# A change to a kernel

A Trainium2 kernel in raw Bass. Each change is traced through the code before it is run; then its result is given, and at the end why.

## The inputs

From the reference program:

~~~python
D_MODEL = 1024
BATCH = 1
SEQ = 256
DEPTH = 2
CHUNK = 64
Q_BLOCK = 128
HEAD_DIM = 64
NEG_INF = -1e30
LN_EPS = 1e-5
RMS_EPS = 1e-6
MLA_HEADS = 8
MLA_Q_RANK = 384
MLA_KV_RANK = 256
MLA_NOPE = 64
MLA_ROPE = 32
MLA_V = 64
ROPE_THETA = 10000.0
SWA_HEADS = 8
SWA_KV_HEADS = 2
SWA_WINDOW = 128
SWA_LEFT_CHUNKS = SWA_WINDOW // CHUNK
FOX_HEADS = 8
CK_HEADS = 8
CK_LEFT_CHUNKS = 8
REL_MAX = 256
REL_TABLE = REL_MAX + CHUNK
D_FF = -(-8 * D_MODEL // (3 * 256)) * 256
DEEPNORM_ALPHA = (2 * DEPTH) ** 0.25
DEEPNORM_BETA = (8 * DEPTH) ** -0.25
AB_SPLITS = (MLA_Q_RANK, MLA_KV_RANK, MLA_ROPE, SWA_HEADS * HEAD_DIM, SWA_KV_HEADS * HEAD_DIM, SWA_KV_HEADS * HEAD_DIM)
CD_SPLITS = (FOX_HEADS * HEAD_DIM,) * 3 + (FOX_HEADS,) + (CK_HEADS * HEAD_DIM,) * 3
AB_MIX = MLA_HEADS * MLA_V + SWA_HEADS * HEAD_DIM
CD_MIX = (FOX_HEADS + CK_HEADS) * HEAD_DIM
DEPTH_2 = 1
HEAD_DIM_2 = 128
MOBA_HEADS = 6
MOBA_BLOCK = 256
MOBA_TOPK = 3
MOBA_QCHUNK = 32
GMLP_GROUPS = 6
def setup_inputs(seed=0):
    out = dict(first_inputs(seed))
    for name, value in second_inputs(seed + 1).items():
        if name != "x":
            out[name + "_2"] = value
    return out
def setup_inputs(seed=0):
    import zlib
    import numpy as np
    out = dict(_drawn_inputs(seed))
    spreads = {}
    factors = {'ab_q_norm': 8.0,
     'ab_kv_norm': 8.0,
     'ab_sinks': 8.0,
     'cd_rel_bias': 7.386,
     'mem_norm_g_2': 8.0,
     'gmlp_ln_g_2': 5.837,
     'b_spatial_2': 4.113}
    for name, (base, spread) in spreads.items():
        noise = np.random.default_rng([zlib.crc32(name.encode()), seed]).standard_normal(out[name].shape)
        drawn = base * np.exp(spread * noise) if base else spread * noise
        out[name] = jnp.asarray(drawn.astype(out[name].dtype))
    for name, factor in factors.items():
        out[name] = (out[name] * factor).astype(out[name].dtype)
    return out
~~~

## The kernel

This version passes the check below. Parts that the changes do not touch are left out, as marked.

~~~python
from collections import namedtuple
from contextlib import ExitStack
import numpy as np
import concourse.bass as bass
from concourse import mybir
F32 = mybir.dt.float32
F32R = mybir.dt.float32r
ACT = mybir.ActivationFunctionType
ALU = mybir.AluOpType
P = 128
TT = 2
S = TT * P
D = 1024
CH = 64
MASKED = -1e30
HALF_D = D // 2
MLA_H, MLA_NOPE, MLA_ROPE, MLA_V = 8, 64, 32, 64
MLA_D = MLA_NOPE + MLA_ROPE
Q_RANK, KV_RANK = 384, 256
SWA_H, SWA_KV, HD = 8, 2, 64
FOX_H = CK_H = 8
AB_W = Q_RANK + KV_RANK + MLA_ROPE + SWA_H * HD + 2 * SWA_KV * HD
CD_W = 3 * FOX_H * HD + FOX_H + 3 * CK_H * HD
FF = 2816
ALPHA = 4 ** 0.25
LN_EPS, RMS_EPS = 1e-5, 1e-6
REL, REL_PITCH = 320, 384
MOBA_H, XA_H, HD2 = 6, 4, 128
AW, BW, CW = MOBA_H * HD2, 6 * 128, XA_H * HD2
ROT2 = 16
NS = 4
SLOT = 1024
LEAD = NS - 1
Gemm = namedtuple("Gemm", "name kc kp n steps c0 u0")
def plan_gemms():
    table = [("ab_in", 8, 2, 480, 3), ("uq", 3, 3, 256, 3), ("ukv", 2, 2, 512, 2), ("mem_k", 8, 2, 512, 1),
             ("mem_v", 8, 2, 512, 1), ("ab_out", 8, 1, 1024, 1), ("up0", 8, 2, 512, 11), ("down0", 22, 1, 1024, 1),
             ("cd_in", 8, 2, 440, 7), ("cd_out", 8, 1, 1024, 1), ("up1", 8, 2, 512, 11), ("down1", 22, 1, 1024, 1),
             ("in_a", 8, 2, 512, 6), ("in_b", 8, 2, 512, 4), ("in_b_end", 8, 4, 256, 1), ("in_c", 8, 2, 512, 2),
             ("gate_a", 8, 2, 512, 2), ("branch_a", 6, 2, 512, 2), ("gate_b", 8, 2, 512, 2),
             ("branch_b", 6, 2, 512, 2), ("gate_c", 8, 2, 512, 2), ("branch_c", 4, 1, 1024, 1),
# ... lines 42 to 48 left out
GEMMS, CHUNKS = plan_gemms()
WIDE = [g.name for g in GEMMS.values() if g.n == D]
WIDTH = [g.kp * g.n for g in GEMMS.values() for _ in range(g.steps * g.kc // g.kp)]
def plan_turns():
    table = [("x0", 8), ("mem", 8), ("cq", 3), ("ckv", 2), ("o0a", 4), ("o0b", 4), ("f0", 8), ("h0", 22), ("x1", 8),
             ("o1a", 4), ("o1b", 4), ("f1", 8), ("h1", 22), ("x2", 8), ("a", 6), ("b", 6), ("c", 4), ("y", 8)]
    plan, at = {}, 0
    for name, kc in table:
        plan[name] = (kc, at)
        at += kc // 2 if name[0] == "h" else TT * -(-kc // 4)
    return plan
TURNS = plan_turns()
def turned_at(names, t, k):
    if isinstance(names, tuple):
        return turned_at(names[k // 4], t, k % 4)
    name = names
    kc, g0 = TURNS[name]
    return g0 + 1 + (k // 2 if name[0] == "h" else t * -(-kc // 4) + k // 4)
AFTER_NORM = ("up0", "cd_in", "up1", "in_a")
POOL_CHUNKS = {GEMMS[name].c0 + 2 + m: 2 * n + m + 1 for n, name in enumerate(AFTER_NORM) for m in range(2)}
STREAMS = {"l0": (0, 16), "l1": (16, 32), "moba": (32, 38), "xa": (38, 42)}
L1_SLOTS = {8: 0, 9: 1, 10: 2, 11: 3, 13: 4, 14: 5, 17: 6, 18: 7, 20: 8, 21: 9, 22: 10, 25: 11, 26: 12, 27: 13}
def paired(h):
    return h < 8 or 16 <= h < 32
def turns_of(h):
    return sum(1 for m in range(h + 1) if not (paired(m) and m % 2))
def qk_buffer(h):
    return (h // 2 if paired(h) else h) % 2
def last_user(h):
    first = h - h % 2 if paired(h) else h
    return max([m for m in range(first) if qk_buffer(m) == qk_buffer(h)], default=-1)
MEM_K, MEM_V, TAB = 0, 1024, 2048
PROJ0, Q0, K0, V0, O0 = 5120, 8000, 9536, 11072, 12096
PROJ1, O1, CUM = 5120, 11280, 13328
A2, B2 = 2048, 8192
ARENA = 14144
def view(base, offset, dims):
    return bass.AP(tensor=base.tensor, offset=base.offset + offset, ap=[base.ap[0]] + [list(d) for d in dims])
def plus(value, i, per_turn):
    return value if i is None else value + i * per_turn
def build_program(nc, d, out):
    with ExitStack() as ctx:
        def sb(name, shape, dt=F32):
            return ctx.enter_context(nc.sbuf_tensor(name, shape, dt))
        def sem(name):
            return ctx.enter_context(nc.semaphore(name))
        stage = sb("stage", [P, NS, SLOT])
        w_hi = sb("w_hi", [P, NS, SLOT], F32R)
        w_lo = sb("w_lo", [P, NS, SLOT], F32R)
        xt_hi = sb("xt_hi", [P, 8, S], F32R)
        xt_lo = sb("xt_lo", [P, 8, S], F32R)
# ... lines 100 to 102 left out
        arena = sb("arena", [P, ARENA])
# ... lines 104 to 118 left out
        eps = sb("eps", [P, 2])
        rms_st = sb("rms_st", [P, 5, 3, 2])
        ln_st = sb("ln_st", [P, 5, 32])
        soft = sb("soft", [P, 4, 5, 2])
        psum = ctx.enter_context(nc.psum_tensor("psum", [P, 8, 512], F32))
        TURN_BANKS = {"cq": (2, 3), "ckv": (2, 3), "o0a": (0, 1), "o1a": (0, 1)}
        QK_BANK, LOGIT_BANK, PT_BANK, O_BANK = 4, 5, 6, 7
        def turn_bank(name, g):
            return psum[:, TURN_BANKS.get(name, (4, 5))[g % 2], :]
        def turn_parts(name, tiles):
            kc, g0 = TURNS[name]
            per = -(-kc // 4)
            return [(g0 + t * per + q, t, 4 * q, min(4, kc - 4 * q)) for t in tiles for q in range(per)]
        staged = [sem(f"staged{s}") for s in range(NS)]
        hi_done, lo_done = sem("hi_done"), sem("lo_done")
        pool_lo = sem("pool_lo")
        chunk_used = sem("chunk_used")
        half_done = sem("half_done")
        acc_free = [sem("acc_free0"), sem("acc_free1")]
        turned, turn_hi, turn_lo = sem("turned"), sem("turn_hi"), sem("turn_lo")
        qk_turned, qk_copied = sem("qk_turned"), sem("qk_copied")
        logits_ready, max_ready, exp_ready = sem("logits_ready"), sem("max_ready"), sem("exp_ready")
        p_turned, p_copied = sem("p_turned"), sem("p_copied")
        pv_ready, head_done = sem("pv_ready"), sem("head_done")
        silu_ready = sem("silu_ready")
        ln_var, ln_sd, x_ready = sem("ln_var"), sem("ln_sd"), sem("x_ready")
        rms_sd, rms_done = sem("rms_sd"), sem("rms_done")
        act_step, dve_step, pool_step = sem("act_step"), sem("dve_step"), sem("pool_step")
        constants_set = sem("constants_set")
        mla_ready, moba_ready = sem("mla_ready"), sem("moba_ready")
        f_abs, f_ln, log_f_ready, cum_ready, cum_copied = (sem("f_abs"), sem("f_ln"), sem("log_f_ready"),
                                                           sem("cum_ready"), sem("cum_copied"))
        rel_ready, wsp_ready = sem("rel_ready"), sem("wsp_ready")
        key_twice = sem("key_twice")
        vn_ready, mixed, gated_b = sem("vn_ready"), sem("mixed"), sem("gated_b")
        y_ready, stored, final_sum = sem("y_ready"), sem("stored"), sem("final_sum")
        loads = ["x0", "x1", "ident", "mem_g", "mem", "gains", "rope", "swa", "masks", "heads", "ln0", "ln1", "ln2",
                 "ln3",
                 "rel", "cum", "sel", "norm_g", "gmlp_g", "final_g", "wsp", "bsp"]
        loaded = {n: sem(f"loaded_{n}") for n in loads}
        def cols(at, width):
            return arena[:, at:at + width]
        def region(at, width):
            return arena[:, at:at + TT * width].rearrange("p (t n) -> p t n", t=TT)
# ... lines 163 to 169 left out
        rel_raw = arena[:, PROJ0:PROJ0 + 8 * 384].rearrange("p (h n) -> p h n", h=8)
        cum_tri = region(CUM, S)
        twice_k = row_g[:, 0:TT * SWA_KV * 2 * HD].rearrange("p (t g n) -> p t g n", t=TT, g=SWA_KV)
        a2 = region(A2, 4 * AW)
# ... lines 174 to 180 left out
        SWA_AT = Q_RANK + KV_RANK + MLA_ROPE
        SWA_GROUP = (2 + SWA_H // SWA_KV) * HD
        FOX_AT = FOX_H
        CK_AT = FOX_AT + 3 * FOX_H * HD
        def pair_columns(h):
            return [h // 2 * 6 * HD + (2 * n + h % 2) * HD for n in range(3)]
# ... lines 187 to 214 left out
            return Head(HD2, HD2 ** -0.5, cut(c2, h * HD2, HD2), cut(mem_k, h * HD2, HD2), cut(mem_v, h * HD2, HD2),
                        None, True, cut(c2, h * HD2, HD2), cut(c2, CW + h * HD2, HD2), None, None)
        def to_turn(h):
            hd = head_of(h)
            if not paired(h):
                return [hd.q(0), hd.q(1), hd.k(0), hd.k(1)]
            both = lambda m: view(m, 0, [[1, 2 * HD]])
            keys = [twice_k[:, t, h // 4, :] if h < 8 else both(hd.k(t)) for t in range(TT)]
            return [both(hd.q(t)) for t in range(TT)] + keys
        def keys0(hd):
            return S if hd.full else P
        def read(name, steps):
            u = GEMMS[name].u0 + steps - 1
            return acc_free[u % 2], TT * (u // 2 + 1)
        def chunk_lo(c):
            return (pool_lo, POOL_CHUNKS[c]) if c in POOL_CHUNKS else (lo_done, c + 1)
        block = ctx.enter_context(nc.Block())
        @block.sync
        def _(sp):
            def load_x(t):
                sp.dma_start(x[:, t, :], d["x"][t * P:(t + 1) * P, :]).then_inc(loaded[f"x{t}"], 16)
            load_x(0)
            sp.dma_start(ident[:, :], d["ident"]).then_inc(loaded["ident"], 16)
            def load_chunk(g, n, i=None):
                c = g.c0 + n
                s, w = c % NS, WIDTH[c]
                if c >= NS or i is not None:
                    sp.wait_ge(lo_done, plus(c - NS + 1, i, NS))
                src = d["w_" + g.name]
                src = src[n] if i is None else src[bass.ds(i * NS + n, 1), :, :].rearrange("a p n -> (a p) n")
                sp.dma_start(stage[:, s, 0:w], src).then_inc(staged[s], 16)
            for g in GEMMS.values():
                chunks = g.steps * g.kc // g.kp
                n = 0
                while g.c0 + n < NS and n < chunks:
                    load_chunk(g, n)
                    n += 1
                    if g.c0 + n == 2:
                        load_x(1)
                turns = (chunks - n) // NS
                if turns >= 2:
                    with sp.Fori(0, turns) as i:
                        for m in range(NS):
                            load_chunk(g, n + m, i)
                    n += turns * NS
                for m in range(n, chunks):
                    load_chunk(g, m)
            for t in range(TT):
                for j in range(2):
                    cut = slice(j * 512, (j + 1) * 512)
                    sp.wait_ge(rms_done, 9 + 2 * t + j)
                    sp.dma_start(out[t * P:(t + 1) * P, cut], a2_out(t)[:, cut]).then_inc(stored, 16)
            sp.wait_ge(stored, 16 * 2 * TT)
        @block.gpsimd
        def _(pool):
            def load(name, dst, src):
                pool.dma_start(dst, src).then_inc(loaded[name], 16)
            def row(src, n):
                return bass.AP(tensor=src.tensor, offset=src.offset, ap=[[0, P], [1, n]])
            pool.memset(no_mask[:, :], 0.0).then_inc(constants_set, 1)
            pool.wait_ge(hi_done, 2)
            load("mem_g", row_g[:, :], row(d["mem_norm_g"], D))
            load("mem", mem_x, d["mem"].rearrange("(t p) n -> p t n", t=TT))
            load("gains", gains, row(d["gains"], Q_RANK + KV_RANK))
            load("heads", head_par[:, :, :].rearrange("p a h -> p (a h)"), row(d["head_par"], 16))
            pool.wait_ge(hi_done, 2 * NS)
            load("swa", table, d["swa"])
            load("rope", rope[:, :, :, :], d["rope"])
            pool.wait_ge(hi_done, 3 * NS)
            load("masks", masks[:, :, :], d["masks"])
            load("ln0", ln_par[:, :, :].rearrange("p a n -> p (a n)"),
                 bass.AP(tensor=d["ln"].tensor, offset=0, ap=[[0, P], [1, 2 * D]]))
            load("bsp", bsp[:, :], d["bsp"])
            load("norm_g", norm_g[:, :], d["norm_g"])
            load("wsp", wsp[:, :, :], d["wsp"])
            pool.wait_ge(loaded["wsp"], 16)
            pool.affine_select(out=wsp[:, :, :], in_=wsp[:, :, :], compare_op=ALU.is_ge, fill=0.0, base=0,
                               pattern=[[0, 6], [1, P]], channel_multiplier=-1).then_inc(wsp_ready, 1)
            pool.wait_ge(qk_turned, SWA_H // 2)
            load("sel", row_g[0:8, :], d["sel"])
            def split_two(name):
                for c in (GEMMS[name].c0 + 2, GEMMS[name].c0 + 3):
                    s, w = c % NS, WIDTH[c]
                    pool.wait_ge(hi_done, c + 1)
                    pool.tensor_tensor(w_lo[:, s, 0:w], stage[:, s, 0:w], w_hi[:, s, 0:w].bitcast(F32), ALU.subtract
                                       ).then_inc(pool_lo, 1)
            split_two(AFTER_NORM[0])
            pool.wait_ge(head_done, STREAMS["l0"][1])
            rel = d["rel"]
            for at, keys in ((0, P), (P, S)):
                load("rel", rel_raw[:, :, at:at + keys],
                     bass.AP(tensor=rel.tensor, offset=0, ap=[[1, P], [REL_PITCH, CK_H], [1, keys]]))
            pool.wait_ge(loaded["rel"], 32)
            for at, keys in ((0, P), (P, S)):
                last = pool.tensor_scalar(table[:, :, at:at + keys],
                                          view(rel_raw[:, 0, 0:1], at + keys - 1, [[384, CK_H], [-1, keys]]),
                                          HD ** 0.5, None, ALU.mult)
            last.then_inc(pool_step, 1)
            pool.wait_ge(pool_step, 1)
            pool.memset(table[0:CH, :, CH:P], MASKED).then_inc(rel_ready, 1)
            pool.memset(table[0:CH, :, P + S - CH:P + S], MASKED).then_inc(rel_ready, 1)
            load("cum", cum_tri, d["cum"])
            for k in range(1, 4):
                pool.wait_ge(x_ready, 2 * TT * k)
                load(f"ln{k}", ln_par[:, :, :].rearrange("p a n -> p (a n)"),
                     bass.AP(tensor=d["ln"].tensor, offset=2 * D * k, ap=[[0, P], [1, 2 * D]]))
                split_two(AFTER_NORM[k])
            pool.wait_ge(logits_ready, STREAMS["l1"][1])
            load("gmlp_g", row_g[:, 0:BW], row(d["gmlp_g"], BW))
            pool.wait_ge(vn_ready, 1)
            load("final_g", row_g[:, :], row(d["final_g"], D))
        @block.tensor
        def _(pe):
            def turn(name, src, ready, tiles=range(TT)):
                for part in turn_parts(name, tiles):
                    turn_part(part, name, src, ready)
            def turn_tile(name, src, t, ready, count):
                for q, part in enumerate(turn_parts(name, [t])):
                    turn_part(part, name, tile_of(src), [(ready, count + q)])
            def turn_part(part, name, src, ready):
                g, t, k0, w = part
                for s, v in ready:
                    pe.wait_ge(s, v)
                if g >= 2:
                    pe.wait_ge(turn_lo, g - 1)
                for k in range(w):
                    last = pe.transpose(turn_bank(name, g)[:, k * P:(k + 1) * P], src(k0 + k, t), ident[:, :])
                last.then_inc(turned, 1)
            def step(g, j, hi, lo, k0=0, turned_by=None, between=None, i=None, per_turn=0, second=None):
# ... lines 344 to 346 left out
                for tiles in passes:
# ... lines 348 to 351 left out
                    for m in range(cps):
                        n = j * cps + m
                        c = g.c0 + n
                        s = c % NS
                        if i is not None:
                            pe.wait_ge(lo_done, plus(c + 1, i, per_turn * cps))
                        for kk in range(g.kp):
                            k = m * g.kp + kk
                            wh, wl = w_hi[:, s, kk * g.n:(kk + 1) * g.n], w_lo[:, s, kk * g.n:(kk + 1) * g.n]
                            for t in tiles:
                                turn_of = turned_by is not None and j == 0 and turned_at(turned_by, t, k)
                                acc = psum[:, 2 * pair + t, 0:g.n]
                                ah, al = hi[:, k0 + k, t * P:(t + 1) * P], lo[:, k0 + k, t * P:(t + 1) * P]
                                if i is None:
                                    pe.wait_ge(hi_done, c + 1)
                                if turn_of:
                                    pe.wait_ge(turn_hi, turn_of)
                                pe.matmul(acc, ah, wh, start=(k == 0), stop=False)
                                if i is None:
                                    pe.wait_ge(*chunk_lo(c))
                                pe.matmul(acc, ah, wl, start=False, stop=False)
                                if turn_of:
# ... lines 374 to 379 left out
            def gemm(name, hi, lo, k0=0, turned_by=None, between=None, second=None):
                g = GEMMS[name]
                for j in range(g.steps):
                    step(g, j, hi, lo, k0, turned_by, between, second=second if j == 0 else None)
            def wide(name, hi, lo, turned_by, k0=0, between=None, head=0, second=None):
# ... lines 385 to 394 left out
                def products(k, t, halves):
# ... lines 396 to 399 left out
                    for a, w in ((ah, w_hi), (ah, w_lo), (al, w_hi)):
                        if w is w_lo:
                            pe.wait_ge(lo_done, c + 1)
                        elif a is ah:
                            pe.wait_ge(hi_done, c + 1)
                            pe.wait_ge(turn_hi, turn_of)
                        else:
# ... lines 407 to 451 left out
                def turn_step(j, i=None):
                    u = g.u0 + j
                    pe.wait_ge(acc_free[u % 2], plus(2 * (u // 2 + 1), i, 2))
                    pe.wait_ge(turn_lo, plus(g0 + j - 1, i, 2))
                    for k in range(2):
                        for t in range(TT):
                            last = pe.transpose(turn_bank(name, g0 + j)[:, (k * TT + t) * P:(k * TT + t + 1) * P],
                                                h_tile[:, j % 2, t, k * P:(k + 1) * P], ident[:, :])
                    last.then_inc(turned, 1)
                cps = g.kc // g.kp
                def one(j, i=None):
                    between = {j * cps + 1: lambda: turn_step(j - 1, i)} if j else None
                    step(g, j, xt_hi, xt_lo, 0, f"f{layer}", between, i, 2, None if j else second)
# ... lines 465 to 471 left out
            def slot(stream, s):
                lo_h, hi_h = STREAMS[stream]
                h = lo_h + s
                if lo_h <= h < hi_h and not (paired(h) and h % 2):
# ... lines 476 to 478 left out
                    if 16 <= h < 32:
                        pe.wait_ge(*read("cd_in", -(-(FOX_AT + pair_columns(h - 16)[2]) // GEMMS["cd_in"].n)))
                    if h == 0 or h == 2:
                        pe.wait_ge(*read("ab_in", 2 if h == 0 else 3))
# ... lines 483 to 490 left out
                if lo_h <= h < hi_h:
# ... lines 492 to 495 left out
                    if 16 <= h < 32:
                        pe.wait_ge(*read("cd_in", -(-(FOX_AT + pair_columns(h - 16)[2] + HD) // GEMMS["cd_in"].n)))
                    dv = hd.v(0).shape[-1]
                    for t in range(TT):
# ... lines 500 to 539 left out
            def slots(stream, *numbers):
                return lambda: [slot(stream, s) for s in numbers]
            tile_of = lambda m, at=0: (lambda k, t: m[:, t, at + k * P:at + (k + 1) * P])
            pe.wait_ge(loaded["ident"], 16)
            def heads_banks(name):
                pe.wait_ge(turn_lo, TURNS[name][1])
            def turn_queries():
                pe.wait_ge(*read("ab_in", 2))
                turn("cq", tile_of(proj0), [(rms_done, 4)])
# ... lines 549 to 559 left out
            def first_results(name, src, heads, free):
                pe.wait_ge(*free)
                turn(name, tile_of(src), [(head_done, heads)])
# ... lines 563 to 565 left out
            def after_norm(name, k):
                return lambda t: turn_tile(name, x, t, x_ready, 4 * k + 2 * t + 1)
            def last_results(name, src, stream, s):
                slots(stream, *s)()
                turn(name, tile_of(src, 4 * P), [(head_done, STREAMS[stream][1])])
# ... lines 571 to 576 left out
            def cumulate():
                pe.wait_ge(log_f_ready, 1)
                pe.wait_ge(loaded["cum"], 16)
                for t in range(TT):
                    last = pe.matmul(psum[0:FOX_H, O_BANK, 0:S], log_f[:, 3, t, :], cum_tri[:, t, :],
                                     start=(t == 0), stop=(t == TT - 1))
                last.then_inc(cum_ready, 1)
# ... lines 584 to 594 left out
            def moba_first():
                heads_banks("a")
                pe.wait_ge(moba_ready, 1)
                pe.wait_ge(*read("in_a", 6))
                slot("moba", 0)
            gemm("in_b", xt_hi, xt_lo, 0, None, {2: moba_first, **{2 + s: slots("moba", s) for s in range(1, 9)}})
            gemm("in_b_end", xt_hi, xt_lo)
            def mix(groups):
                for g in groups:
                    if g == 0:
                        pe.wait_ge(vn_ready, 1)
                        pe.wait_ge(wsp_ready, 1)
                    if g >= 2:
                        pe.wait_ge(gated_b, g - 1)
                    pe.matmul(psum[:, PT_BANK + g % 2, 0:S].rearrange("p (t n) -> p t n", t=TT), wsp[:, g, :],
                              b2[:, :, BW + g * P:BW + (g + 1) * P], start=True, stop=True).then_inc(mixed, 1)
# ... lines 611 to 614 left out
            def xa_first():
                pe.wait_ge(*read("in_c", 2))
                heads_banks("b")
                pe.wait_ge(gated_b, 6)
                slot("xa", 0)
# ... lines 620 to 631 left out
        def _(act):
            done = {"chunks": 0, "steps": 0, "due": 0}
            def settle(ins):
                done["steps"] += 1
                ins.then_inc(act_step, 1)
                act.wait_ge(act_step, done["steps"])
            def split_hi(c, i=None, per_turn=0):
                s, w = c % NS, WIDTH[c]
                act.wait_ge(staged[s], plus(16 * (c // NS + 1), i, 16 * per_turn // NS))
                if c >= NS or i is not None:
                    act.wait_ge(chunk_used, plus(c - NS + 1, i, per_turn))
                act.copy(w_hi[:, s, 0:w], stage[:, s, 0:w]).then_inc(hi_done, 1)
            def split_to(c):
                while done["chunks"] < min(c, CHUNKS):
                    split_hi(done["chunks"])
                    done["chunks"] += 1
            def gemm(name, evacuate=None, between=None, after=()):
                g = GEMMS[name]
                cps = g.kc // g.kp
                for j in range(g.steps):
                    for n in range(j * cps, (j + 1) * cps):
                        done["due"] = g.c0 + n + 1 + LEAD
                        if evacuate is not None and n == (j + 1) * cps - 1:
                            for s, v in after if j == 0 else ():
                                act.wait_ge(s, v)
                            pair = (g.u0 + j) % 2
                            act.wait_ge(chunk_used, g.c0 + n + 1)
                            for t in range(TT):
                                evacuate(j, t, psum[:, 2 * pair + t, :]).then_inc(acc_free[pair], 1)
# ... lines 661 to 663 left out
            def turn(name, hi, k0=0, tiles=range(TT)):
                for part in turn_parts(name, tiles):
                    turn_part(part, name, hi, k0)
            def turn_part(part, name, hi=xt_hi, k0=0):
                g, t, k, w = part
                act.wait_ge(turned, g + 1)
                act.copy(hi[:, k0 + k:k0 + k + w, t * P:(t + 1) * P],
                         turn_bank(name, g)[:, 0:w * P].rearrange("p (k n) -> p k n", k=w)).then_inc(turn_hi, 1)
            def turn_scaled(part, name="x2"):
                g, t, k, w = part
                act.wait_ge(loaded["norm_g"], 16)
                act.wait_ge(turned, g + 1)
                for n in range(w):
                    last = act.activation(xt_hi[:, k + n, t * P:(t + 1) * P], turn_bank(name, g)[:, n * P:(n + 1) * P],
                                          ACT.Copy, scale=norm_g[:, k + n:k + n + 1])
                last.then_inc(turn_hi, 1)
            def turn_hidden(layer, j, dst, i=None):
                name = f"h{layer}"
                g = TURNS[name][1] + j
                act.wait_ge(turned, plus(g + 1, i, 2))
                act.copy(dst, turn_bank(name, g).rearrange("p (k n) -> p k n", k=2)).then_inc(turn_hi, 1)
            def wide(name, between=None):
                g = GEMMS[name]
                for k in range(g.kc):
                    done["due"] = min(g.c0 + k + 1 + LEAD, g.c0 + g.kc)
                    if between and k in between:
                        between[k]()
                    split_to(done["due"])
# ... lines 692 to 715 left out
            def slots(stream, *numbers):
                return lambda: [slot(stream, s) for s in numbers]
            def rms(k, src, junk, n, ready, tiles=range(TT)):
                for t in tiles:
                    for s, v in ready(t) if callable(ready) else ready:
                        act.wait_ge(s, v)
                    settle(act.activation(junk, src(t), ACT.Square, accum_out=rms_st[:, k, 0, t:t + 1]))
                    act.activation(rms_st[:, k, 1, t:t + 1], rms_st[:, k, 0, t:t + 1], ACT.Sqrt, scale=1.0 / n,
                                   bias=eps[:, 1:2]).then_inc(rms_sd, 1)
            def deviation(k, t, which_eps=0):
                act.wait_ge(ln_var, TT * k + t + 1)
                act.activation(ln_st[:, k, 28 + t:29 + t], ln_st[:, k, 25 + 2 * t:26 + 2 * t], ACT.Sqrt,
                               bias=eps[:, which_eps:which_eps + 1]).then_inc(ln_sd, 1)
            def norm_and_turn(k, name):
                end = done["chunks"]
                act.preload_act_table(ACT.Sqrt)
                deviation(k, 0)
                split_to(end + LEAD)
                first, last = turn_parts(name, [0])
                turn_part(first, name)
                split_to(end + NS)
                turn_part(last, name)
                deviation(k, 1)
                turn(name, xt_hi, 0, [1])
            def copy_to(dst):
                return lambda j, t, acc: act.copy(*dst(j, t, acc))
            def up(layer):
# ... lines 743 to 745 left out
                def one(j, i=None):
# ... lines 747 to 755 left out
                    pair = (g.u0 + j) % 2
                    act.wait_ge(chunk_used, plus(g.c0 + (j + 1) * cps, i, 2 * cps))
                    for t in range(TT):
                        act.activation(u_tile[:, j % 2, t, :], psum[:, 2 * pair + t, 0:256], ACT.Silu
# ... lines 760 to 768 left out
            def down(layer):
                wide(f"down{layer}", {1: lambda: turn_hidden(layer, 10, ht_hi[:, 20:22, :])})
# ... lines 771 to 774 left out
            def memory_norm():
                act.wait_ge(constants_set, 3)
                rms(0, lambda t: mem_x[:, t, :], arena[:, Q0:Q0 + D], D, [(loaded["mem"], 16)])
            def low_rank_norms():
                rms(1, lambda t: proj0[:, t, 0:Q_RANK], arena[:, K0:K0 + Q_RANK], Q_RANK, [read("ab_in", 2)])
                rms(2, lambda t: proj0[:, t, Q_RANK:Q_RANK + KV_RANK], arena[:, K0:K0 + KV_RANK], KV_RANK, [])
            def first_slot():
                act.wait_ge(loaded["heads"], 16)
                slot("l0", 0)
# ... lines 784 to 790 left out
            def split_kv(j, t, acc):
                kv = acc.rearrange("p (h n) -> p h n", h=4)
                settle(act.copy(k0[:, t, 4 * j:4 * j + 4, 0:MLA_NOPE], kv[:, :, 0:MLA_NOPE]))
                return act.copy(v0[:, t, 4 * j:4 * j + 4, :], kv[:, :, MLA_NOPE:])
# ... lines 795 to 806 left out
            def log_sigmoid():
                act.wait_ge(f_abs, 1)
                settle(act.activation(log_f[:, 2, :, :], log_f[:, 1, :, :], ACT.Exp, scale=-1.0))
                act.activation(log_f[:, 1, :, :], log_f[:, 2, :, :], ACT.Ln, bias=1.0).then_inc(f_ln, 1)
# ... lines 811 to 834 left out
            def pieces(dst, gate_from):
                def evacuate(j, t, acc, n=512):
                    at = j * 512
                    cut = min(max(gate_from - at, 0), n)
                    if 0 < cut < n:
                        settle(act.activation(dst[:, t, at:at + cut], acc[:, 0:cut], ACT.Copy, scale=root(t)))
                    if cut < n:
                        return act.activation(dst[:, t, at + cut:at + n], acc[:, cut:n], ACT.Silu,
                                              scale=root(t))
                    return act.activation(dst[:, t, at:at + n], acc[:, 0:n], ACT.Copy, scale=root(t))
                return evacuate
# ... lines 846 to 850 left out
            def gate(j, t, acc):
                return act.activation(sig[:, t, j * 512:(j + 1) * 512], acc, ACT.Sigmoid, scale=root(t))
# ... lines 853 to 876 left out
        def _(dve):
            done = {"chunks": 0, "steps": 0}
            def settle(ins):
                done["steps"] += 1
                ins.then_inc(dve_step, 1)
                dve.wait_ge(dve_step, done["steps"])
            def split_lo(c, i=None, per_turn=0):
                s, w = c % NS, WIDTH[c]
                dve.wait_ge(hi_done, plus(c + 1, i, per_turn))
                dve.tensor_tensor(w_lo[:, s, 0:w], stage[:, s, 0:w], w_hi[:, s, 0:w].bitcast(F32), ALU.subtract
                                  ).then_inc(lo_done, 1)
            def split_to(c):
                while done["chunks"] < min(c, CHUNKS):
                    split_lo(done["chunks"])
                    done["chunks"] += 1
            def gemm(name, evacuate=None, between=None):
                g = GEMMS[name]
                cps = g.kc // g.kp
                for j in range(g.steps):
                    for n in range(j * cps, (j + 1) * cps):
                        if evacuate is not None and n == (j + 1) * cps - 1:
                            u = g.u0 + j
                            dve.wait_ge(chunk_used, g.c0 + n + 1)
                            for t in range(TT):
                                evacuate(j, t, psum[:, 2 * (u % 2) + t, 0:g.n], acc_free[u % 2],
# ... lines 902 to 905 left out
            def turn(name, hi, lo, k0=0, tiles=range(TT)):
                for part in turn_parts(name, tiles):
                    turn_part(part, hi, lo, k0, name)
            def turn_part(part, hi, lo, k0, name):
                g, t, k, w = part
                dst = (slice(None), slice(k0 + k, k0 + k + w), slice(t * P, (t + 1) * P))
                dve.wait_ge(turn_hi, g + 1)
                if name == "x2":
                    for n in range(w):
                        dst = (slice(None), k + n, slice(t * P, (t + 1) * P))
                        last = dve.scalar_tensor_tensor(lo[dst], turn_bank(name, g)[:, n * P:(n + 1) * P],
                                                        norm_g[:, k + n:k + n + 1], hi[dst].bitcast(F32),
                                                        ALU.mult, ALU.subtract)
                    last.then_inc(turn_lo, 1)
                    return
                dve.tensor_tensor(lo[dst], turn_bank(name, g)[:, 0:w * P].rearrange("p (k n) -> p k n", k=w),
                                  hi[dst].bitcast(F32), ALU.subtract).then_inc(turn_lo, 1)
            def turn_hidden(layer, j, at, i=None):
                name = f"h{layer}"
                g = TURNS[name][1] + j
                dve.wait_ge(turn_hi, plus(g + 1, i, 2))
                dve.tensor_tensor(ht_lo[:, at, :], turn_bank(name, g).rearrange("p (k n) -> p k n", k=2),
                                  ht_hi[:, at, :].bitcast(F32), ALU.subtract).then_inc(turn_lo, 1)
            def wide(name, between=None):
                g = GEMMS[name]
                for k in range(g.kc):
                    if between and k in between:
                        between[k]()
                    split_to(min(g.c0 + k + 1 + LEAD, g.c0 + g.kc))
            def halves(name, t, evacuate):
                g = GEMMS[name]
                for j in range(2):
                    if (t, j) == (1, 1):
                        dve.wait_ge(chunk_used, g.c0 + g.kc)
                    else:
                        dve.wait_ge(half_done, 3 * WIDE.index(name) + 2 * t + j + 1)
                    u = g.u0 + j
                    evacuate(j, t, psum[:, 2 * (u % 2) + t, :], acc_free[u % 2], 2 * (u // 2) + t + 1)
# ... lines 944 to 994 left out
            def slots(stream, *numbers):
                return lambda: [slot(stream, s) for s in numbers]
            def rms(k, src, dst, gain, tiles=range(TT)):
                for t in tiles:
                    dve.wait_ge(rms_sd, TT * k + t + 1)
                    settle(dve.reciprocal(rms_st[:, k, 2, t:t + 1], rms_st[:, k, 1, t:t + 1]))
                    dve.scalar_tensor_tensor(dst(t), src(t), rms_st[:, k, 2, t:t + 1], gain, ALU.mult, ALU.mult
                                             ).then_inc(rms_done, 1)
            def statistics(k, t, n, part):
                return dve.bn_stats(ln_st[:, k, 12 * t + 6 * n:12 * t + 6 * n + 6], part)
            def variance(k, t):
                dve.bn_aggr(ln_st[:, k, 24 + 2 * t:26 + 2 * t], ln_st[:, k, 12 * t:12 * t + 12]).then_inc(ln_var, 1)
            def deviate(k, t, m, gain, first=True):
                r = ln_st[:, k, 30 + t:31 + t]
                if first:
                    dve.wait_ge(ln_sd, TT * k + t + 1)
                    dve.reciprocal(r, ln_st[:, k, 28 + t:29 + t])
                settle(dve.scalar_tensor_tensor(m, m, ln_st[:, k, 24 + 2 * t:25 + 2 * t], gain,
                                                ALU.subtract, ALU.mult))
                return r
            def sum_tile(k, name, t):
                def evacuate(j, t, acc, freed, count):
                    part = x[:, t, j * 512:(j + 1) * 512]
                    dve.scalar_tensor_tensor(part, part, ALPHA, acc, ALU.mult, ALU.add).then_inc(freed, 1)
                halves(name, t, evacuate)
                for j in range(2):
                    u = GEMMS[name].u0 + j
                    dve.wait_ge(acc_free[u % 2], 2 * (u // 2) + t + 1)
                    last = statistics(k, t, j, x[:, t, j * 512:(j + 1) * 512])
                settle(last)
                variance(k, t)
            def norm_tile(k, t):
                dve.wait_ge(loaded[f"ln{k}"], 16)
                for j in range(2):
                    part = x[:, t, j * 512:(j + 1) * 512]
                    r = deviate(k, t, part, ln_par[:, 0, j * 512:(j + 1) * 512], j == 0)
                    dve.scalar_tensor_tensor(part, part, r, ln_par[:, 1, j * 512:(j + 1) * 512],
                                             ALU.mult, ALU.add).then_inc(x_ready, 1)
            def turn_and_split(name):
                for part in turn_parts(name, [0]):
                    split_to(done["chunks"] + 1)
                    turn_part(part, xt_hi, xt_lo, 0, name)
            def join_pool():
                for _ in range(2):
                    dve.wait_ge(*chunk_lo(done["chunks"]))
                    dve.nop().then_inc(lo_done, 1)
                    done["chunks"] += 1
            def norm_and_turn(k, projection, name):
                sum_tile(k, projection, 0)
                norm_tile(k, 0)
                turn_and_split(name)
                sum_tile(k, projection, 1)
                norm_tile(k, 1)
                turn(name, xt_hi, xt_lo, 0, [1])
                join_pool()
            def rotate(a, b, cos, sin, tmp):
                settle(dve.tensor_tensor(tmp(0), a, cos, ALU.mult))
                settle(dve.tensor_tensor(tmp(1), b, sin, ALU.mult))
                settle(dve.tensor_tensor(tmp(2), a, sin, ALU.mult))
                settle(dve.tensor_tensor(tmp(3), b, cos, ALU.mult))
                settle(dve.tensor_tensor(a, tmp(0), tmp(1), ALU.subtract))
                settle(dve.tensor_tensor(b, tmp(2), tmp(3), ALU.add))
            def angles(n, heads):
                return view(rope[:, n, :, :], 0, [[16, TT], [0, heads], [1, 16]])
            def up(layer):
                g, name = GEMMS[f"up{layer}"], f"h{layer}"
                cps = g.kc // g.kp
                silus = layer * 2 * g.steps
                def one(j, i=None):
                    for m in range(cps):
                        if i is None:
                            split_to(g.c0 + j * cps + m + 1 + LEAD)
                        else:
                            split_lo(g.c0 + j * cps + m + LEAD, i, 2 * cps)
                        if m == 1 and j:
                            k = 2 * (j - 1)
# ... lines 1071 to 1076 left out
                one(0)
                assert done["chunks"] == g.c0 + cps + LEAD
                with dve.Fori(0, 4) as i:
                    for s in range(2):
                        one(1 + s, i)
                done["chunks"] += 8 * cps
                one(9)
                one(10)
            def down(layer):
                wide(f"down{layer}", {1: lambda: turn_hidden(layer, 10, slice(20, 22))})
# ... lines 1087 to 1091 left out
            def memory_norm():
                dve.wait_ge(loaded["mem_g"], 16)
                rms(0, lambda t: mem_x[:, t, :], lambda t: mem_x[:, t, :], row_g[:, :])
            def copy_key(g):
                dve.wait_ge(*read("ab_in", 2 + g))
                at = SWA_AT + g * SWA_GROUP
                dve.tensor_copy(twice_k[:, :, g, :].rearrange("p t (a n) -> p t a n", a=2),
                                view(proj0[:, 0, at:at + HD], 0, [[AB_W, TT], [0, 2], [1, HD]])
                                ).then_inc(key_twice, 1)
            def first_slot():
                dve.wait_ge(loaded["swa"], 16)
                dve.wait_ge(loaded["heads"], 16)
                slot("l0", 0)
            def low_rank_norms():
                dve.wait_ge(loaded["gains"], 16)
                rms(1, lambda t: proj0[:, t, 0:Q_RANK], lambda t: proj0[:, t, 0:Q_RANK], gains[:, 0:Q_RANK])
                rms(2, lambda t: proj0[:, t, Q_RANK:Q_RANK + KV_RANK], lambda t: proj0[:, t, Q_RANK:Q_RANK + KV_RANK],
                    gains[:, Q_RANK:])
            def mla_keys():
                dve.wait_ge(loaded["rope"], 16)
                tmp = lambda n: arena[:, K0 + 512 + n * 64:K0 + 512 + n * 64 + TT * 16].rearrange(
                    "p (t h n) -> p t h n", t=TT, h=1)
                kr = proj0[:, :, Q_RANK + KV_RANK:SWA_AT].rearrange("p t (h n) -> p t h n", h=1)
                rotate(kr[:, :, :, 0:16], kr[:, :, :, 16:32], angles(0, 1), angles(1, 1), tmp)
                settle(dve.tensor_copy(k0[:, :, :, MLA_NOPE:],
                                       view(proj0[:, 0, Q_RANK + KV_RANK:SWA_AT], 0,
                                            [[AB_W, TT], [0, MLA_H], [1, MLA_ROPE]])))
# ... lines 1119 to 1125 left out
            def mla_queries():
                dve.wait_ge(*read("uq", 3))
                q = q0.rearrange("p t (h n) -> p t h n", h=MLA_H)
                rotate(q[:, :, :, 64:80], q[:, :, :, 80:96], angles(0, 8), angles(1, 8),
                       lambda n: proj0[:, :, n * P:(n + 1) * P].rearrange("p t (h n) -> p t h n", h=8))
                dve.nop().then_inc(mla_ready, 1)
                slot("l0", 5)
            gemm("ukv", None, {0: mla_queries, 1: slots("l0", 6)})
# ... lines 1134 to 1143 left out
            def forget_abs():
                dve.wait_ge(*read("cd_in", 1))
                f = proj1[:, :, 0:FOX_H]
                bias = view(head_par[:, 1, :], 0, [[0, TT], [1, 8]])
                settle(dve.tensor_tensor(log_f[:, 0, :, :], f, bias, ALU.add))
                dve.scalar_tensor_tensor(log_f[:, 1, :, :], log_f[:, 0, :, :], -1.0, log_f[:, 0, :, :],
                                         ALU.mult, ALU.max).then_inc(f_abs, 1)
            def forget_log():
                dve.wait_ge(f_ln, 1)
                dve.scalar_tensor_tensor(log_f[:, 3, :, :], log_f[:, 0, :, :], 0.0, log_f[:, 1, :, :],
                                         ALU.min, ALU.subtract).then_inc(log_f_ready, 1)
            def copy_cumulated():
                dve.wait_ge(cum_ready, 1)
                dve.tensor_copy(cum_k[0:FOX_H, :], psum[0:FOX_H, O_BANK, 0:S]).then_inc(cum_copied, 1)
            gemm("cd_in", None, {4: forget_abs, 5: forget_log, 7: copy_cumulated,
                                 **{n: slots("l1", s) for n, s in L1_SLOTS.items()},
            24: lambda: turn("o1a", ht_hi, ht_lo)})
            wide("cd_out", {0: slots("l1", 14), 1: slots("l1", 15), 2: slots("l1", 16),
                            3: lambda: [slots("l1", 17, 18)(), turn("o1b", ht_hi, ht_lo, 4)]})
            norm_and_turn(2, "cd_out", "f1")
            up(1)
            down(1)
            def second_root(t):
                dve.wait_ge(rms_sd, TT * 3 + t + 1)
                dve.reciprocal(rms_st[:, 3, 2, t:t + 1], rms_st[:, 3, 1, t:t + 1]).then_inc(rms_done, 1)
            sum_tile(3, "down1", 0)
            norm_tile(3, 0)
            turn_and_split("x2")
            second_root(0)
            sum_tile(3, "down1", 1)
            norm_tile(3, 1)
            for part in turn_parts("x2", [1]):
                turn_part(part, xt_hi, xt_lo, 0, "x2")
            second_root(1)
            join_pool()
            def moba_positions():
                dve.wait_ge(*read("in_a", 3))
                tmp = lambda n: region(12800, 4 * 96)[:, :, n * 96:(n + 1) * 96].rearrange(
                    "p t (h n) -> p t h n", h=MOBA_H)
                for at in (0, AW):
                    m = a2[:, :, at:at + AW].rearrange("p t (h n) -> p t h n", h=MOBA_H)
                    rotate(m[:, :, :, 0:ROT2], m[:, :, :, ROT2:2 * ROT2], angles(2, MOBA_H), angles(3, MOBA_H), tmp)
                dve.nop().then_inc(moba_ready, 1)
            gemm("in_a", None, {13: moba_positions})
            def gmlp_stats():
                dve.wait_ge(*read("in_b", 3))
                for t in range(TT):
                    for n in range(2):
                        last = statistics(4, t, n, b2[:, t, BW + n * 384:BW + (n + 1) * 384])
                settle(last)
                for t in range(TT):
                    variance(4, t)
            def gmlp_norm():
                dve.wait_ge(loaded["gmlp_g"], 16)
                for t in range(TT):
                    v = b2[:, t, BW:2 * BW]
                    last = dve.tensor_scalar(v, v, deviate(4, t, v, row_g[:, 0:BW]), None, ALU.mult)
                last.then_inc(vn_ready, 1)
            gemm("in_b", None, {**{2 + s: slots("moba", s) for s in range(9)}, 13: gmlp_stats, 15: gmlp_norm})
            gemm("in_b_end")
            def gate_b(groups):
                dve.wait_ge(*read("in_b_end", 1))
                for g in groups:
                    dve.wait_ge(mixed, g + 1)
                    u = b2[:, :, g * P:(g + 1) * P]
                    acc = psum[:, PT_BANK + g % 2, 0:S].rearrange("p (t n) -> p t n", t=TT)
                    settle(dve.scalar_tensor_tensor(u, acc, bsp[:, g:g + 1], u, ALU.add, ALU.mult))
                    dve.tensor_tensor(u, u, b2[:, :, 2 * BW + g * P:2 * BW + (g + 1) * P], ALU.mult
                                      ).then_inc(gated_b, 1)
# ... lines 1213 to 1215 left out
            def branch(n):
                def evacuate(j, t, acc, freed, count):
                    y, s = y2[:, t, j * 512:(j + 1) * 512], sig[:, t, j * 512:(j + 1) * 512]
                    dve.tensor_tensor(s if n else y, acc, s, ALU.mult).then_inc(freed, 1)
                    if n:
                        dve.wait_ge(freed, count)
                        dve.tensor_tensor(y, y, s, ALU.add).then_inc(y_ready, 1)
                return evacuate
# ... lines 1224 to 1241 left out
            def last_residual(j, t, acc, freed, count):
                part = x[:, t, j * 512:(j + 1) * 512]
                dve.tensor_tensor(part, part, acc, ALU.add).then_inc(x_ready, 1)
# ... lines 1245 to 1256 left out
def chunks_of(w, name):
    g = GEMMS[name]
    w = w.reshape(g.kc // g.kp, g.kp, P, g.steps, g.n).transpose(3, 0, 2, 1, 4)
    return np.ascontiguousarray(w.reshape(-1, P, g.kp * g.n))
# ... lines 1261 to 1265 left out
    def tiles(m):
        return np.concatenate([m[0:P, 0:P], m[P:S, :]], 1)
    slopes = np.exp2(-8.0 * np.arange(1, SWA_H + 1) / SWA_H)
    swa = np.stack([tiles(np.where(window < 0, MASKED, -s * np.abs(q - k) * HD ** 0.5)) for s in slopes], 1)
    def angles(theta, width):
        inv = np.float32(theta) ** (-np.arange(0, width, 2, dtype=np.float32) / np.float32(width))
        a = (np.arange(S, dtype=np.float32)[:, None] * inv[None, :].astype(np.float32)).astype(np.float64)
        return [f(a).reshape(TT, P, width // 2).transpose(1, 0, 2) for f in (np.cos, np.sin)]
# ... lines 1274 to 1278 left out
def kernel(**inputs):
# ... lines 1280 to 1284 left out
    in_a, in_b, in_c, gate_a, gate_b, gate_c = (w2[:, cut[n]:cut[n + 1]] for n in range(6))
# ... lines 1286 to 1291 left out
    def by_head(w):
        return w.reshape(D, 3, 4, 2 * HD).transpose(0, 2, 1, 3).reshape(D, 3 * 8 * HD)
    cd = np.concatenate([cd[:, 3 * n:3 * n + FOX_H], by_head(cd[:, :3 * n]), by_head(cd[:, 3 * n + FOX_H:])], 1)
    def up_of(layer):
        g, u = (a[n][layer].reshape(D, FF // 256, 256) for n in ("ffn_w_gate", "ffn_w_up"))
        return np.stack([g, u], 2).reshape(D, 2 * FF)
# ... lines 1298 to 1317 left out
    d = {n: nc.dram_tensor(f"in_{n}", m.shape, mybir.dt.from_np(m.dtype), kind="ExternalInput").ap()
         for n, m in arrays.items()}
    out = nc.dram_tensor("out_x", (S, D), F32, kind="ExternalOutput").ap()
# ... lines 1321 to 1324 left out
~~~

## The check

Each version is built for the chip and then run in the instruction-level simulator with its race detector on. The run must end, and the outputs must be finite and agree with the reference within bounds. A version can fail by a data race, a semaphore race, a deadlock, NaN or inf, wrong values, a read of memory that it has not written, or a refusal by the build. The simulator fills memory that was never written with NaN and refuses most reads of bytes that still belong to an earlier tile. The race detector takes semaphore waits and drains, with what follows from them, as order. Queue order serves between TensorE's matmuls and transposes, except in the row-tile case below; on another engine it does not order a compute instruction's write after an earlier compute instruction's read, whatever the distance. It also counts as data races, when nothing orders them, two engines on one PSUM bank and 32-partition quadrant, reads included; two matmuls from different row tiles of one tiling mode into one bank and quadrant; and two Pool instructions in which different Q7 cores both read or both write the same 16 partitions, the cores being counted from each operand's start partition. A wait on an engine's compute instruction covers its earlier compute instructions. Most reads of SBUF or PSUM bytes last written under another tensor's name are refused, padding included.

## Change 1, to the kernel above

~~~diff
--- before.py
+++ after.py
@@ -64,8 +64,6 @@
     name = names
     kc, g0 = TURNS[name]
     return g0 + 1 + (k // 2 if name[0] == "h" else t * -(-kc // 4) + k // 4)
-AFTER_NORM = ("up0", "cd_in", "up1", "in_a")
-POOL_CHUNKS = {GEMMS[name].c0 + 2 + m: 2 * n + m + 1 for n, name in enumerate(AFTER_NORM) for m in range(2)}
 STREAMS = {"l0": (0, 16), "l1": (16, 32), "moba": (32, 38), "xa": (38, 42)}
 L1_SLOTS = {8: 0, 9: 1, 10: 2, 11: 3, 13: 4, 14: 5, 17: 6, 18: 7, 20: 8, 21: 9, 22: 10, 25: 11, 26: 12, 27: 13}
 def paired(h):
@@ -131,7 +129,6 @@
             return [(g0 + t * per + q, t, 4 * q, min(4, kc - 4 * q)) for t in tiles for q in range(per)]
         staged = [sem(f"staged{s}") for s in range(NS)]
         hi_done, lo_done = sem("hi_done"), sem("lo_done")
-        pool_lo = sem("pool_lo")
         chunk_used = sem("chunk_used")
         half_done = sem("half_done")
         acc_free = [sem("acc_free0"), sem("acc_free1")]
@@ -227,7 +224,7 @@
             u = GEMMS[name].u0 + steps - 1
             return acc_free[u % 2], TT * (u // 2 + 1)
         def chunk_lo(c):
-            return (pool_lo, POOL_CHUNKS[c]) if c in POOL_CHUNKS else (lo_done, c + 1)
+            return lo_done, c + 1
         block = ctx.enter_context(nc.Block())
         @block.sync
         def _(sp):
@@ -292,13 +289,6 @@
                                pattern=[[0, 6], [1, P]], channel_multiplier=-1).then_inc(wsp_ready, 1)
             pool.wait_ge(qk_turned, SWA_H // 2)
             load("sel", row_g[0:8, :], d["sel"])
-            def split_two(name):
-                for c in (GEMMS[name].c0 + 2, GEMMS[name].c0 + 3):
-                    s, w = c % NS, WIDTH[c]
-                    pool.wait_ge(hi_done, c + 1)
-                    pool.tensor_tensor(w_lo[:, s, 0:w], stage[:, s, 0:w], w_hi[:, s, 0:w].bitcast(F32), ALU.subtract
-                                       ).then_inc(pool_lo, 1)
-            split_two(AFTER_NORM[0])
             pool.wait_ge(head_done, STREAMS["l0"][1])
             rel = d["rel"]
             for at, keys in ((0, P), (P, S)):
@@ -313,12 +303,12 @@
             pool.wait_ge(pool_step, 1)
             pool.memset(table[0:CH, :, CH:P], MASKED).then_inc(rel_ready, 1)
             pool.memset(table[0:CH, :, P + S - CH:P + S], MASKED).then_inc(rel_ready, 1)
-            load("cum", cum_tri, d["cum"])
             for k in range(1, 4):
                 pool.wait_ge(x_ready, 2 * TT * k)
+                if k == 1:
+                    load("cum", cum_tri, d["cum"])
                 load(f"ln{k}", ln_par[:, :, :].rearrange("p a n -> p (a n)"),
                      bass.AP(tensor=d["ln"].tensor, offset=2 * D * k, ap=[[0, P], [1, 2 * D]]))
-                split_two(AFTER_NORM[k])
             pool.wait_ge(logits_ready, STREAMS["l1"][1])
             load("gmlp_g", row_g[:, 0:BW], row(d["gmlp_g"], BW))
             pool.wait_ge(vn_ready, 1)
@@ -1034,19 +1024,14 @@
                 for part in turn_parts(name, [0]):
                     split_to(done["chunks"] + 1)
                     turn_part(part, xt_hi, xt_lo, 0, name)
-            def join_pool():
-                for _ in range(2):
-                    dve.wait_ge(*chunk_lo(done["chunks"]))
-                    dve.nop().then_inc(lo_done, 1)
-                    done["chunks"] += 1
             def norm_and_turn(k, projection, name):
                 sum_tile(k, projection, 0)
                 norm_tile(k, 0)
                 turn_and_split(name)
+                split_to(done["chunks"] + 2)
                 sum_tile(k, projection, 1)
                 norm_tile(k, 1)
                 turn(name, xt_hi, xt_lo, 0, [1])
-                join_pool()
             def rotate(a, b, cos, sin, tmp):
                 settle(dve.tensor_tensor(tmp(0), a, cos, ALU.mult))
                 settle(dve.tensor_tensor(tmp(1), b, sin, ALU.mult))
@@ -1170,12 +1155,12 @@
             norm_tile(3, 0)
             turn_and_split("x2")
             second_root(0)
+            split_to(done["chunks"] + 2)
             sum_tile(3, "down1", 1)
             norm_tile(3, 1)
             for part in turn_parts("x2", [1]):
                 turn_part(part, xt_hi, xt_lo, 0, "x2")
             second_root(1)
-            join_pool()
             def moba_positions():
                 dve.wait_ge(*read("in_a", 3))
                 tmp = lambda n: region(12800, 4 * 96)[:, :, n * 96:(n + 1) * 96].rearrange(
~~~

### Trace

1. Hunks in order.
 (a) `AFTER_NORM` and `POOL_CHUNKS` are deleted.
 (b) Semaphore `pool_lo` is deleted.
 (c) `chunk_lo(c)` always returns `lo_done, c + 1`.
 (d) Pool loses `split_two` and its first call, on slots 2 and 3 of `up0`'s first four chunks.
 (e) Pool's `load("cum", ...)` moves to after `x_ready >= 4`; `split_two(AFTER_NORM[k])` goes from the k loop.
 (f) DVE loses `join_pool`; `norm_and_turn` gains `split_to(done["chunks"] + 2)` between tile 0's turn and `sum_tile(k, projection, 1)`.
 (g) The `x2` sequence gets the same, after `second_root(0)`.

2. Names. In the printed lines, `pool_lo`, `POOL_CHUNKS`, `AFTER_NORM`, `split_two` and `join_pool` occur only where the diff removes them. PE's calls use `pe.wait_ge(*chunk_lo(c))`, still defined with a pair. Parts of `step` and `products` are left out; nothing printed there names the removed objects.

3. Counts of `lo_done`. Before, DVE gave c0 and c0+1 by `split_lo`, then two nops raised it for c0+2 and c0+3. Now four `split_lo` calls raise it by four. `done["chunks"]` ends at c0+4 either way. In `up`, `one(0)` has cps = 8/2 = 4 and calls `split_to(c0 + m + 4)` for m = 0..3: the first is empty and the last reaches c0+7. The assertion wants c0 + 4 + 3 = c0+7, so it holds. Inside the loop the offsets start from c0 + 4 + 3, also unchanged. Only DVE's compute instructions increment `lo_done`, so no semaphore race arises.

4. Slot reuse in the new splits. `split_lo(c0+2)` writes `w_lo[:, s, ...]`. It waits `hi_done >= c0+3`; ACT's `split_hi` waited `chunk_used >= c - NS + 1` before that increment. So PE's reads of the slot's previous chunk are ordered before the write. Stage data is covered by `staged[s]`, also waited by ACT. SP refills the stage after `lo_done >= c - 3`, now incremented by the actual reader rather than a nop. The instruction is the same SBUF subtract that DVE uses for every other chunk; operands start at partition 0, so no quadrant difference arises.

5. Can the earlier DVE wait deadlock in `norm_and_turn`? DVE now waits `hi_done >= c0+4` before `sum_tile(k, projection, 1)`, which produces `ln_var` for tile 1. ACT's order is `deviation(k, 0)`, `split_to(end + LEAD)`, `turn_part(first)`, `split_to(end + NS)`, `turn_part(last)`, `deviation(k, 1)`. Here end = c0, so hi c0+3 is issued before ACT needs tile 1's `ln_var`. Moreover, DVE's second tile 0 turn part already waits the `turn_hi` that follows hi c0+3 on ACT. By the time DVE reaches the new call, `hi_done` can already stand at c0+4. That hi needs `chunk_used >= c0`, the end of the wide product on PE, which the old order needed at the same place. No new cycle closes there.

6. PE's side. The first `up0` step (tile 0 pass) now waits `lo_done >= c0+3` and c0+4, supplied before `sum_tile(.., 1)`. For tile 1 PE waits `x_ready` and `turn_hi`, which follow on DVE and ACT. DVE's `sum_tile` for tile 1 waits `half_done` and `chunk_used` from the wide product, which step 5 shows already complete. So PE's tile 0 work and DVE's tile 1 work do not wait on each other.

7. The `x2` variant. DVE waits `rms_sd >= 7` in `second_root(0)`, then hi c0+3 of `in_a`, then does tile 1. ACT's sequence there is left out. A cycle would need ACT to issue hi c0+3 only after a deviation of tile 1. DVE's two tile 0 parts also need `turn_hi` from that sequence, but the printed lines do not fix where the split lies. This stays open, with no printed fault.

8. Moved `cum`. `cum_tri` covers 13328..13840; `O0` covers 12096..14144, so the load overwrites layer 0's head outputs. Formerly `split_two("up0")` waited hi c0+4, hence the end of `ab_out`. Without it, the old place after `head_done >= 16` could precede PE's transposes of `o0b`. The new place waits `x_ready >= 4`: `norm_tile(0, 1)` follows `sum_tile(0, "ab_out", 1)`, whose (1,1) half waits `chunk_used >= g.c0 + g.kc`. Those products consume the turned o0, so the transposes are earlier. The overlap is closed by that wait. The reader, `cumulate`, still waits `loaded["cum"]` for 16, and nothing Pool needs to reach k = 1 depends on `cd_in`.

9. `rel` now loads without the hi wait, right after `head_done >= 16`. `rel_raw` covers 5120..8192: proj0 and the first 192 columns of q0. Its layer 0 readers are norms, rotations, PE's turns of `cq` and `ckv`, DVE's key copies, the head transposes and the PV products, all feeding heads counted in `head_done`. `ab_out` reads turned O0 (12096 upward), away from both `rel_raw` and the table 2048..5120. Can any table read be outstanding? SWA logits use it before their heads finish, so the same wait covers it; `slot`'s body is left out.

10. Lost ordering in the other direction: formerly PE waited `pool_lo` 3, after Pool's `rel_raw` reads, before `cd_in` results overwrite 5120 upward. Is it still ordered? Pool waits `pool_step >= 1` after the last `tensor_scalar`, covering both reads, before it reaches the `ln1` load. `norm_tile(1, ..)` waits `loaded["ln1"]`, then raises `x_ready`; PE's turn of `x1` waits that, and ACT evacuates `cd_in` after `chunk_used`. The chain survives through `ln1`.

11. Other Pool waits. `gmlp_g` into `row_g` keeps `logits_ready >= 32`, and `final_g` keeps `vn_ready`. `ln2` and `ln3` keep `x_ready` 8 and 12, after DVE's last reads of `ln_par`. `wsp` uses its own semaphore. No read loses its producer.

12. Weighing. No fault appears in the printed lines. The riskiest new access is the `cum` DMA over O0, closed by `pool.wait_ge(x_ready, 2 * TT * k)` at k = 1. The remaining doubt is ACT's unseen order at `x2`, which could only hang. A pass is the forecast.

Verdict before the run: it passes the check (chance of passing: 88 in 100).

### Result

The version passed the check. It also gave the right result on a Trainium2 chip.

## Why change 1 passed

A near version failed with a data race:

~~~text
RaceCondition: Single-core race (core 0)
WRITE(arena) without proper synchronization with prior op READ(arena) which is PE instruction #597, but this WRITE is only synchronized with PE instructions through #592. The current op is SDMA packets on SWDGE queue 0 (qPoolDynamic) engines 0,1,2,3,4,5,6,7,8,9,10,11,12,13,14,15 (#14 on engine 0).
Prior Instruction I-1944 :  PE Matmult wait:S[turn_lo]>=14 out=[dt.float32@psum_set+2560:[[4096, 128], [1, 128]]] in=[dt.float32@ident_set:[[128, 128], [1, 128]], dt.float32@arena_set+13632:[[14144, 128], [1, 128]]] start_tensor_calc=True stop_tensor_calc=True is_transpose=True tile_size=(128, 128) tile_position=(0, 0) 
[cut]
~~~

From that version to this one:

~~~diff
--- before.py
+++ after.py
@@ -304,7 +304,8 @@
             pool.memset(table[0:CH, :, CH:P], MASKED).then_inc(rel_ready, 1)
             pool.memset(table[0:CH, :, P + S - CH:P + S], MASKED).then_inc(rel_ready, 1)
-            load("cum", cum_tri, d["cum"])
             for k in range(1, 4):
                 pool.wait_ge(x_ready, 2 * TT * k)
+                if k == 1:
+                    load("cum", cum_tri, d["cum"])
                 load(f"ln{k}", ln_par[:, :, :].rearrange("p a n -> p (a n)"),
                      bass.AP(tensor=d["ln"].tensor, offset=2 * D * k, ap=[[0, P], [1, 2 * D]]))
~~~

The place that could most easily have broken is the DMA of `cum` into `cum_tri`. `CUM` is 13328 and the region is 2 × 256 wide, so it covers arena columns 13328 to 13840, inside the layer 0 head outputs that start at `O0` = 12096.

In the kernel before the change, `split_two(AFTER_NORM[0])` stood ahead of that load and waited `hi_done` for `up0`'s third and fourth chunks. With `split_two` gone, `head_done` at 16 says that the outputs are written, not that PE has transposed them.

The near version shows this: its load stood before the k loop, and the message names a PE transpose reading `arena_set+13632`, inside the region, as the prior read, against a Pool-queue DMA write (`qPoolDynamic`) synchronized with PE only through #592, while the read is #597. The message as shown does not print the write's address, but `load("cum", ...)` is the only access that the two versions place differently, and `cum_tri` holds the column read.

In this version the load follows `pool.wait_ge(x_ready, 2 * TT * k)` with k = 1. `x_ready` reaches 4 only after `norm_tile(0, 1)`, behind `sum_tile`'s wait on `chunk_used` for the last `ab_out` chunk; those products use the transposed outputs, so the transposes are done.

The deciding rule comes from the check and the message: a DMA write needs a wait that covers another engine's earlier read.

The trace in hindsight. Step 8 decided it: the `cum` overlap with `O0`, the order that `split_two` had given, and the new wait that replaces it; the near version's message bears this out. Step 8's "overwrites layer 0's head outputs" concerns columns 13328 to 13840 and is right.

One detail is false, and nothing rests on it: step 1 (d) says slots 2 and 3, but with `up0` starting at chunk 33 by the table, its third and fourth chunks, 35 and 36, fall by `c % NS` in slots 3 and 0. Step 7 left ACT's `x2` order open because its lines are left out; the pass settles that no hang occurs there. Steps 2, 8 and 9 also rest partly on left-out lines of `step`, `products`, `wide` and `slot`; the run found no race in them.

To carry over. When a block with waits is removed from a queue, check each later DMA on that queue that overwrites a shared region: the removed waits may have been its only order after the old contents' last reader.
